# A change to a kernel

A Trainium2 kernel in raw Bass. Each change is traced through the code before it is run; then its result is given, and at the end why.

## The inputs

From the reference program:

~~~python
D_MODEL = 2048
BATCH = 1
SEQ = 256
DEPTH = 2
N_HEADS = 32
HEAD_DIM = 64
SWA_KV_HEADS = 4
SWA_WINDOW = 128
Q_BLOCK = 128
NSA_KV_HEADS = 4
CMP_LEN = 32
CMP_STRIDE = 16
CMP_HIDDEN = 512
SEL_LEN = 64
SEL_TOPK = 16
NSA_WINDOW = 512
D_FF = 5632
CONV_WIDTH = 3
RMS_EPS = 1e-6
MASK_VALUE = -1e30
FORCE_VALUE = 1e30
N_MIXERS = 2
N_SWA_LAYERS = (DEPTH + 1) // 2
N_NSA_LAYERS = DEPTH // 2
SWA_IN = N_HEADS * HEAD_DIM + 2 * SWA_KV_HEADS * HEAD_DIM
NSA_IN = N_HEADS * HEAD_DIM + 6 * NSA_KV_HEADS * HEAD_DIM + 3 * N_HEADS
F32 = jnp.float32
kernel_name = 'hybrid_swa_sink_nsa_convffn'
_drawn_inputs = setup_inputs
def setup_inputs(seed: int = 0) -> dict:
    key = jax.random.key(seed)
    ks = iter(jax.random.split(key, 32))
    def rnd(shape, scale):
        return jax.random.normal(next(ks), shape, jnp.float32) * scale
    HD = N_HEADS * HEAD_DIM
    return {
        'x': rnd((BATCH, SEQ, D_MODEL), 1.0),
        'norm_g': 1.0 + rnd((DEPTH, 4, D_MODEL), 0.02),
        'swa_w_in': rnd((N_SWA_LAYERS, D_MODEL, SWA_IN), D_MODEL ** -0.5),
        'swa_b_in': rnd((N_SWA_LAYERS, SWA_IN), 0.02),
        'swa_sinks': rnd((N_SWA_LAYERS, N_HEADS), 0.5),
        'swa_w_o': rnd((N_SWA_LAYERS, HD, D_MODEL), HD ** -0.5),
        'swa_b_o': rnd((N_SWA_LAYERS, D_MODEL), 0.02),
        'nsa_w_in': rnd((N_NSA_LAYERS, D_MODEL, NSA_IN), D_MODEL ** -0.5),
        'nsa_cmp_pe': rnd((N_NSA_LAYERS, 2, CMP_LEN, HEAD_DIM), 0.1),
        'nsa_cmp_w1': rnd((N_NSA_LAYERS, 2, CMP_LEN * HEAD_DIM, CMP_HIDDEN), (CMP_LEN * HEAD_DIM) ** -0.5),
        'nsa_cmp_b1': rnd((N_NSA_LAYERS, 2, CMP_HIDDEN), 0.02),
        'nsa_cmp_w2': rnd((N_NSA_LAYERS, 2, CMP_HIDDEN, HEAD_DIM), CMP_HIDDEN ** -0.5),
        'nsa_cmp_b2': rnd((N_NSA_LAYERS, 2, HEAD_DIM), 0.02),
        'nsa_w_o': rnd((N_NSA_LAYERS, HD, D_MODEL), HD ** -0.5),
        'ffn_w_gate': rnd((DEPTH, D_MODEL, D_FF), D_MODEL ** -0.5),
        'ffn_w_up': rnd((DEPTH, D_MODEL, D_FF), D_MODEL ** -0.5),
        'ffn_conv_w': rnd((DEPTH, CONV_WIDTH, D_FF), CONV_WIDTH ** -0.5),
        'ffn_conv_b': rnd((DEPTH, D_FF), 0.02),
        'ffn_w_down': rnd((DEPTH, D_FF, D_MODEL), D_FF ** -0.5),
    }
def setup_inputs(seed=0):
    import zlib
    import numpy as np
    out = dict(_drawn_inputs(seed))
    spreads = {}
    factors = {'nsa_cmp_b1': 6.862, 'nsa_cmp_b2': 4.131, 'ffn_conv_b': 3.557}
    for name, (base, spread) in spreads.items():
        noise = np.random.default_rng([zlib.crc32(name.encode()), seed]).standard_normal(out[name].shape)
        drawn = base * np.exp(spread * noise) if base else spread * noise
        out[name] = jnp.asarray(drawn.astype(out[name].dtype))
    for name, factor in factors.items():
        out[name] = (out[name] * factor).astype(out[name].dtype)
    return out
~~~

## The kernel

This version passes the check below. Parts that the changes do not touch are left out, as marked.

~~~python
from contextlib import ExitStack
import numpy as np
import concourse.bass as bass
from concourse import mybir
F32 = mybir.dt.float32
F32R = mybir.dt.float32r
ALU = mybir.AluOpType
ACT = mybir.ActivationFunctionType
P = 128
S = 256
D = 2048
F = 5632
# ... lines 13 to 19 left out
UT = UNIT // P
# ... lines 21 to 37 left out
KC1, KS1, KW1, WK1, WV1, Q1, O1, FF1, DN1 = 35, 36, 37, 38, 39, 40, 44, 48, 70
# ... lines 39 to 65 left out
    without = [b for base in (O0, DN0, O1, DN1) for b in range(base, base + 4)]
# ... lines 67 to 125 left out
def build_program(nc, x, gains, stream, b_in, b_o, sinks, conv, pe, b1, w2, b2k, b2v, w_gates, out):
    with ExitStack() as ctx:
# ... lines 128 to 171 left out
            hs = sb("hs", [KT, 2 * S], F32R, c)
        with ExitStack() as c:
            bo_rows = sb("bo_rows", [D], F32, c)
            gain_rows = sb("gain_rows", [D], F32, c)
# ... lines 176 to 250 left out
        half_ready, evacuated = sem("half_ready"), sem("evacuated")
# ... lines 252 to 260 left out
        x_ready, x_turned, h_hi_ready, h_ready = sem("x_ready"), sem("x_turned"), sem("h_hi_ready"), sem("h_ready")
        x_squared, y_squared, total_sq = sem("x_squared"), sem("y_squared"), sem("total_sq")
        root_ready, r_ready, diag_ready = sem("root_ready"), sem("r_ready"), sem("diag_ready")
        r_spread, rnorm_ready = sem("r_spread"), sem("rnorm_ready")
        y_first, y_scaled = sem("y_first"), sem("y_scaled")
# ... lines 266 to 327 left out
        def set_of(u):
            if u in (KV0, KC1):
# ... lines 330 to 389 left out
        def _(pool):
# ... lines 391 to 456 left out
            for layer in range(2):
                if layer == 1:
                    pool.wait_ge(chunk_used, first_chunk(KC1))
                    nc.gpsimd.memset(blocks[0][:, :, :, GROUPS * NC:HD].bitcast(F32), 0.0).then_inc(pads_ready, 1)
                    nc.gpsimd.memset(blocks[1][:, :, :, GROUPS * NC:HD].bitcast(F32), 0.0).then_inc(pads_ready, 1)
                bias_tables(layer)
                if layer == 1:
                    pool.wait_ge(gates_ready, 1)
                    pool.wait_ge(vc_rep_ready, 1)
                    mask_values(0)
                def normalize(m):
                    i, kind = pair_item(layer, m)
                    g = group_pair(layer, m)[0]
                    if kind == "cmp":
                        return
                    b, n = block_of(layer, m)
                    pool.wait_ge(recip_ready, items_through(layer, m))
                    pool.sem_inc(passed_pool, 1)
                    ends = (0, P, CAUSAL)
                    for h, s in enumerate(pair_heads(layer, m)):
                        i, kind = attention_items(layer)[s]
                        if kind == "swa":
                            e = probs[:, b % 2, n, h, :]
                            nc.gpsimd.tensor_tensor(e[:, P:S], e[:, P:S], e[:, S:CAUSAL], ALU.add).then_inc(rows_merged, 1)
                            nc.gpsimd.tensor_scalar(e[:, 0:P], e[:, 0:P], recip[:, n, h, 0:1], 1.0, ALU.mult, ALU.mult)
                            pool.wait_ge(rows_merged, 2 * m + h + 1)
                            nc.gpsimd.tensor_scalar(e[:, P:S], e[:, P:S], recip[:, n, h, 1:2], 1.0, ALU.mult,
                                                    ALU.mult).then_inc(probs_ready, 1)
                            continue
                        for t in range(TT):
                            e = probs[:, b % 2, n, h, ends[t]:ends[t + 1]]
                            r = recip[:, n, h, t:t + 1]
                            c = 3 * HPG * g + 3 * i + {"sel": 1, "win": 2}[kind]
                            ins = nc.gpsimd.tensor_scalar(e, e, r, gates[:, t, c:c + 1], ALU.mult, ALU.mult)
                        ins.then_inc(probs_ready, 1)
                def mask_turned(m):
                    n = m % 2
                    pool.wait_ge(turned_copied, items_through(layer, m))
                    nc.gpsimd.affine_select(out=turned[:, n, :, S:CAUSAL], in_=turned[:, n, :, P:S], compare_op=ALU.is_ge,
                                            fill=0.0, base=0, pattern=[[0, 2], [1, P]],
                                            channel_multiplier=-1).then_inc(turned_masked, 1)
                def next_bias(m):
                    g = group_pair(layer, m)[0]
                    if g == GROUPS - 1:
                        return
                    for h, s in enumerate(pair_heads(layer, m)):
                        i, kind = attention_items(layer)[s]
                        if kind == "sel":
                            continue
                        pool.wait_ge(scores_read, item(layer, m, h) + 1)
                        pool.sem_inc(passed_pool, 1)
                        t = bias_c[:].rearrange("p a b n -> p (a b n)") if kind == "cmp" else bias[:, i, :]
                        nc.gpsimd.tensor_scalar(t, t, 0.25, 1.0, ALU.mult, ALU.mult).then_inc(bias_ready, 1)
                for m in range(PAIRS[layer]):
                    normalize(m)
                    next_bias(m)
                    if layer == 0 and m > 0:
                        mask_turned(m - 1)
                    if layer == 1 and m > HPG and group_pair(layer, m)[1] == 2:
                        mask_values(group_pair(layer, m)[0])
                if layer == 0:
                    mask_turned(PAIRS[0] - 1)
                ff = FF0 if layer == 0 else FF1
                pool.wait_ge(chunk_used, first_chunk(ff))
                nc.gpsimd.tensor_copy(cw[:].rearrange("p a b -> p (a b)"), conv_sb[:, layer, 0, :]).then_inc(cw_ready, 1)
                with pool.Fori(1, NF) as f:
                    pool.wait_ge(conv_step, f * 3 + layer * 3 * NF)
                    nc.gpsimd.tensor_copy(cw[:].rearrange("p a b -> p (a b)"),
                                          conv_sb[:, layer, f, :]).then_inc(cw_ready, 1)
        @block.tensor
        def _(pe):
            mm = nc.tensor.matmul
            def chunk(c, last_c, g, slot, u, rhs, width, kt0, at, tile_before=None, spread=0, low_ready=0):
                w = width
                for j in range(CK):
                    first, final = c == 0 and j == 0, c == last_c and j == CK - 1
                    r = rhs(kt0 + j)
                    def high(t):
                        cols = slice(j * UNIT + t * P, j * UNIT + (t + 1) * P)
                        return mm(sets[set_of(u)][:, t, 0:2 * w], whi[:, slot, cols], r, start=first, stop=final)
                    def low(t):
                        cols = slice(j * UNIT + t * P, j * UNIT + (t + 1) * P)
                        return mm(sets[set_of(u)][:, t, w:2 * w], wlo[:, slot, cols], r[:, 0:w], start=False, stop=False)
                    if first and low_ready:
                        pe.wait_ge(lo_ready, g + 1)
# ... lines 542 to 547 stand in the diff
                            low(t)
                        pe.wait_ge(h_half, low_ready)
                        for t in range(UT):
                            mm(sets[set_of(u)][:, t, w:2 * w], whi[:, slot, t * P:(t + 1) * P], r[:, w:2 * w], start=False,
                               stop=False)
                        continue
                    for t in range(UT + 1):
                        if t < UT:
                            if tile_before and t % CK == 0:
                                tile_before(c * UT + j * CK + t // CK)
                            if c == 0 and j == 0 and at is not None:
                                pe.wait_ge(evacuated, at + t)
                            if c == 0 and j == 0 and t == UT - 1 and spread:
                                pe.wait_ge(rnorm_ready, spread + 1)
                            if j == 0 and t == 0:
                                pe.wait_ge(lo_ready, g + 1)
                        if final:
                            if t < UT:
                                low(t)
                            if t > 0:
                                last = high(t - 1)
                        else:
                            if t < UT:
                                high(t)
                            if t > 0:
                                last = low(t - 1)
                last.then_inc(chunk_used, 1)
            def unit(u, source, lp=None, width=S, waits=None, tile_before=None, after_chunk=None, spread=0, low_ready=0):
                n = CH
                v = before_in_set(u)
                more_g, more_e = (lp[0] * lp[1], lp[0] * lp[2]) if lp else (0, 0)
                at = None if v is None else more_e + (UT * v + 1)
                for c in range(n):
                    g0 = first_chunk(u) + c
                    if waits:
                        waits(c)
                    chunk(c, n - 1, more_g + g0, g0 % RING, u, lambda kt: source[:, kt, :], width, CK * c, at,
                          tile_before, spread, low_ready)
                    if after_chunk:
                        after_chunk(c)
            def token_chunk(u, k, source, c, g, tile_before=None):
                n = CHF if source is hid else CH
                if c == n - 1:
                    turns = [(j, t, i) for t in range(TT) for j in range(CK) for i in range(3)]
                else:
                    turns = [(j, t, i) for j in range(CK) for i in range(3) for t in range(TT)]
                for m, (j, t, i) in enumerate(turns):
                    kt = CK * c + j
                    cols = slice(j * UNIT, (j + 1) * UNIT)
                    if tile_before and m % 3 == 0:
                        tile_before(m // 3)
                    if kt == 0 and i == 0:
                        pe.wait_ge(evacuated, UT * (u if u == O1 else u - 1))
                    if m == 0:
                        pe.wait_ge(lo_ready, g + 1)
                    part = slice(S * (i == 2) + t * P, S * (i == 2) + (t + 1) * P)
                    w = wlo if i == 1 else whi
                    final = kt == CK * n - 1 and i == 2
                    ins = mm(sets[0][:, CK * (k % 2) + t, :], source[:, kt, part], w[:, g % RING, cols],
                             start=kt == 0 and i == 0, stop=final)
                    if final and t == 0:
                        ins.then_inc(y_first, 1)
                ins.then_inc(chunk_used, 1)
            def token_unit(u, k, source, waits=None):
                for c in range(CHF if source is hid else CH):
                    if waits:
                        waits(c)
                    token_chunk(u, k, source, c, first_chunk(u) + c)
            def output_pair(u, waits, before):
                for n, (k, c) in enumerate(PAIR_ORDER):
                    if (u, k, c) == (O1, 1, 0):
                        pe.wait_ge(scores_read, items_before(1, GROUPS - 1))
                    waits(c)
                    token_chunk(u + k, k, os_, c, first_chunk(u) + n,
                                (lambda tile, n=n: before(n * UT + tile)) if n * UT <= LAST_SLOT else None)
            def turn_x(n, c):
                if n == 0:
                    pe.wait_ge(x_in[c], 16)
                    if c >= 2:
                        pe.wait_ge(x_copied, c - 1)
                elif n < 4 and c == 0:
# ... lines 629 to 683 left out
            def q_chunk(u, c, g, banks, tile_before=None):
                slot = g % RING
                for j in range(CK):
# ... lines 687 to 692 left out
                    for n, (t, i) in enumerate(turns):
                        if tile_before and n % 6 == 0:
                            tile_before(c * UT + j * CK + n // 6)
                        if kt == 0 and n == 0:
                            if u in (Q0 + 1, KW1):
                                pe.wait_ge(rnorm_ready, 1 if u < KW1 else 3)
                            if u in (Q0 + 2, Q0 + 3):
                                pe.wait_ge(evacuated, UT * (u - 1))
                            if u in (Q1, Q1 + 1):
                                pe.wait_ge(evacuated, UT * ((KW1 if u == Q1 else KS1) + 1))
                        if kt == 0 and n in (0, 6) and u in (Q1 + 2, Q1 + 3):
                            pe.wait_ge(evacuated, UT * (u - 1) + (2 if n == 0 else 4))
# ... lines 705 to 720 left out
            def attention(layer, host):
# ... lines 722 to 727 left out
                def scores(m, n):
# ... lines 729 to 732 left out
                    elif m >= 1 and (n == 0 or g == GROUPS - 1):
# ... lines 734 to 736 left out
                    if kind == "cmp":
                        for p in range(HPG // 2):
                            pe.wait_ge(evacuated, UT * (q0 + g) + p + 1)
# ... lines 740 to 743 left out
                    if kind == "swa":
                        pe.wait_ge(evacuated, UT * (q0 + g) + i // 2 + 1)
# ... lines 746 to 839 left out
            def compress_chunk(u, c, g):
                n = u - WK1
                if c == 0:
                    pe.wait_ge(block_ready, n + 1)
                    pe.wait_ge(pads_ready, n + 1)
                    pe.wait_ge(evacuated, UT * (KC1 + 1))
# ... lines 846 to 860 left out
            def gate_products(c):
                o = sets[1][0:96, 1, :]
                if c == 0:
                    pe.wait_ge(wg_ready, 1)
                    pe.wait_ge(evacuated, UT * (KC1 + 1))
# ... lines 866 to 925 left out
            for layer in range(2):
# ... lines 927 to 935 left out
                else:
                    turn_x(n, 0)
                    unit(KC1, hs, waits=h_waits(n), tile_before=mid_chunk(n), low_ready=n)
# ... lines 939 to 962 left out
                def hid_waits(c):
                    if c % 2 == 0 and c // 2 >= NF - 2:
                        pe.wait_ge(hid_ready, NF * layer + c // 2 + 1)
                    elif c == 0:
# ... lines 967 to 984 left out
        def _(act):
# ... lines 986 to 1025 left out
            def square_x(n, q):
# ... lines 1027 to 1030 left out
                for t in range(TT):
                    if q > 0:
                        act.wait_ge(x_squared, 8 * n + 2 * (q - 1) + t + 1)
                    elif n > 0:
# ... lines 1035 to 1093 left out
            def y_evac(u, n, k):
                biased = O0 <= u < O0 + 4
                def evac():
                    for t in range(TT):
                        act.wait_ge(y_first if t == 0 else chunk_used, 4 * n + k + 1 if t == 0 else end_of(u))
                        src = sets[0][:, CK * (k % 2) + t, :]
                        if biased:
                            act.wait_ge(evacuated, UT * u + CK * (t + 1))
# ... lines 1102 to 1204 left out
            for layer in range(2):
# ... lines 1206 to 1208 left out
                else:
                    prenorm(2, 4, KC1)
                    def kc_evac():
# ... lines 1212 to 1215 left out
                        unit_first_half(KC1)
                    unit(KC1, kc_evac, done=CH)
# ... lines 1218 to 1263 left out
                def q_bias(u):
                    if layer == 1:
                        return
                    for t in range(UT):
                        act.wait_ge(prepared, 2)
                        act.wait_ge(q_scaled, UT * (u - Q0) + t + 1)
                        A(qg[:, t, :], qg[:, t, :], ACT.Identity,
                          bias=b_q[:, UT * (u - Q0) + t:UT * (u - Q0) + t + 1]).then_inc(evacuated, 1)
# ... lines 1272 to 1347 left out
        def _(dve):
# ... lines 1349 to 1368 left out
            def add_halves(u, dst, lp=None, scale=None, width=S):
                _, more_e = loop_terms(lp)
                st = set_of(u)
                for t in range(UT):
# ... lines 1373 to 1378 left out
                    ins.then_inc(evacuated, 1)
# ... lines 1380 to 1436 left out
                make_diag()
                split(first_chunk(Q0) + 1)
                split(first_chunk(Q0) + 2)
                add_halves(KV0, lambda t: (k_raw if t < 2 else v_raw)[:, 0, t % 2, :])
                split(first_chunk(Q0) + RING - 1)
            def after_q0_split(c):
                if c == RING:
                    spread_to_rnorm(0)
                if c == RING + 1:
                    times_r(KV0, k_raw[:, 0], 1)
                if c == RING + 2:
                    times_r(KV0, v_raw[:, 0], 2)
                if c == RING + 3:
                    dve.wait_ge(const_in, 16 * N_CONST)
                    V.tensor_scalar(b_q[:], b_in_sb[:, 0:16], -HD ** -0.5, None, ALU.mult).then_inc(prepared, 1)
                    V.tensor_scalar(neg_sinks[:], sinks_sb[:], -1.0, None, ALU.mult).then_inc(prepared, 1)
                if c == RING + 4:
                    dve.wait_ge(kv_biased, 2)
                    duplicate(0)
                if c == RING + 6:
                    dve.wait_ge(v_ready, 1)
                    V.tensor_tensor(v_nat[:, 0, 1, :], v_nat[:, 0, 1, :], v_nat[:, 0, 0, :], ALU.subtract).then_inc(v_parted, 1)
            def row_of_r(tiles):
                return rnorm[:].unsqueeze(1).to_broadcast([P, tiles, S])
            def scale_y(u, n, k, t):
                cols = slice(k * UNIT, (k + 1) * UNIT)
                gain = gain_rows[:, cols].rearrange("p (a f) -> p a f", a=CK)
                part = y[:, CK * k:CK * (k + 1), t, :]
                dve.wait_ge(y_squared, 8 * n + 2 * k + t + 1)
                if O0 <= u < O0 + 4:
                    V.tensor_tensor(part, part, gain, ALU.mult).then_inc(y_scaled, 1)
                    return
                V.tensor_tensor(part, sets[0][:, CK * (k % 2) + t, :].rearrange("p (a f) -> p a f", a=CK), gain,
                                ALU.mult).then_inc(evacuated, CK)
            def y_evac(u, n, k):
                def evac():
                    if k == 0:
                        dve.wait_ge(rows_in, 16 * (n + 1))
                        if u == O0:
                            dve.wait_ge(bo_in, 16)
                    if O0 <= u < O0 + 4:
                        bias_row = bo_rows[:, k * UNIT:(k + 1) * UNIT].rearrange("p (a f) -> p a f", a=CK)
                        for t in range(TT):
                            dve.wait_ge(y_first if t == 0 else chunk_used, 4 * n + k + 1 if t == 0 else end_of(u))
                            V.tensor_tensor(y[:, CK * k:CK * (k + 1), t, :],
                                            sets[0][:, CK * (k % 2) + t, :].rearrange("p (a f) -> p a f", a=CK), bias_row,
                                            ALU.add).then_inc(evacuated, CK)
                    for t in range(TT if k < 3 else 1):
                        scale_y(u, n, k, t)
                    if k == 2:
                        part_of_y(n)
                return evac
            def add_y(lo, hi, done, by, f=slice(0, FC)):
                for t in range(TT):
                    ins = V.scalar_tensor_tensor(x_sb[:, lo:hi, t, f], y[:, lo:hi, t, f], r_token[:, t:t + 1],
                                                 x_sb[:, lo:hi, t, f], ALU.mult, ALU.add)
                ins.then_inc(done, by)
            def norms(n, u_last, gain, u=None):
                if n == 0:
                    dve.wait_ge(y_scaled, 7)
                else:
                    dve.wait_ge(evacuated, UT * u_last + CK)
                def last_y():
                    scale_y(u_last, n, 3, 1)
                    if n == 0:
                        dve.wait_ge(y_scaled, 8)
                    else:
                        dve.wait_ge(evacuated, UT * (u_last + 1))
                if u is None:
                    for t in range(TT):
                        inverse_of_y(n, t)
                    make_diag()
                    for c in range(TURNED_SUMS, CH):
                        add_y(c, c + 1, x_ready, 1)
                        if c == 4:
                            last_y()
                    return
                g0 = first_chunk(u)
                for t in range(TT):
                    inverse_of_y(n, t)
# ... lines 1517 to 1528 stand in the diff
                low_of_h(n + 1, gain, 3)
                add_y(6, 8, x_ready, 2)
                split(g0 + 5)
                low_of_h(n + 1, gain, 4)
                split(g0 + 6)
                low_of_h(n + 1, gain, 5)
                split(g0 + 7)
                token_sum(sq_x, x_squared, 8 * (n + 2))
                low_of_h(n + 1, gain, 6)
                token_inverse(n + 1)
                make_diag()
                low_of_h(n + 1, gain, 7)
            def spread_to_rnorm(n):
                dve.wait_ge(r_spread, n + 1)
                if n == 0:
                    V.tensor_copy(post_rows[0:5 * KT, :], norm_banks[0][0:5 * KT, UT - 1, S:S + P]).then_inc(rows_turned, 1)
                V.tensor_copy(rnorm[:], norm_banks[n][:, UT - 1, 0:S]).then_inc(rnorm_ready, 1)
                dve.wait_ge(rnorm_ready, n + 1)
            def times_r(u, t, k):
                dve.wait_ge(evacuated, UT * (u + 1))
                V.tensor_tensor(t, t, row_of_r(t.shape[1]), ALU.mult).then_inc(summed, 1)
                dve.wait_ge(summed, k)
            def attention(layer, host):
                if layer == 0:
                    at = pair_steps()[host]
                else:
                    scoring = block_steps()[0][host]
                def add_bias(m, h):
                    g, n = group_pair(layer, m)
                    i, kind = attention_items(layer)[attention_pairs(layer)[n][h]]
                    b = 0 if kind == "cmp" else block_of(layer, m)[1]
                    dve.wait_ge(scores_ready, item(layer, m, h) + 1)
                    dve.wait_ge(bias_ready, bias_made(layer, g, i, kind))
                    if kind == "cmp":
                        if g > 0:
                            dve.wait_ge(probs_turned, items_before(layer, g - 1) + 1)
                        flat = probs_c[:].rearrange("p a b n -> p (a b n)")
                        V.tensor_tensor(flat, ps_scores[0][0][:, 0:TT * HPG * NP], bias_c[:].rearrange("p a b n -> p (a b n)"),
                                        ALU.add).then_inc(scores_read, 1)
                        dve.wait_ge(scores_read, item(layer, m, h) + 1)
                        V.tensor_reduce(low_c[:], probs_c[:], mybir.AxisListType.X, ALU.min).then_inc(cmp_step, 1)
                        dve.wait_ge(cmp_step, g * 6 + 1)
                        V.tensor_scalar(low_c[:], low_c[:], NO_KEY, None, ALU.min).then_inc(cmp_step, 1)
                        dve.wait_ge(cmp_step, g * 6 + 2)
                        V.tensor_tensor(probs_c[:], probs_c[:], low_c[:].unsqueeze(3).to_broadcast([P, TT, HPG, NP]),
                                        ALU.subtract).then_inc(cmp_step, 1)
                        return
                    dve.sem_inc(passed_dve, 1)
                    ends = (0, P, CAUSAL)
                    for t in range(TT):
                        cols = slice(ends[t], ends[t + 1])
                        ins = V.tensor_tensor_reduce(
                            out=scored[:, b, h, cols], in0=ps_scores[score_set(layer, g, b)][h][:, cols], in1=bias[:, i, cols], scale=1.0,
                            scalar=neg_sinks[:, g * HPG + i:g * HPG + i + 1] if kind == "swa" else NO_KEY,
                            op0=ALU.add, op1=ALU.min, accum_out=neg_max[:, b, h, t:t + 1])
                    ins.then_inc(scores_read, 1)
                def reciprocals(m):
                    g = group_pair(layer, m)[0]
                    i, kind = pair_item(layer, m)
                    dve.wait_ge(exp_ready, items_through(layer, m))
                    if kind == "cmp":
                        V.tensor_reduce(sum_c[:], probs_c[:], mybir.AxisListType.X, ALU.add).then_inc(cmp_step, 1)
                        dve.wait_ge(cmp_step, g * 6 + 4)
                        V.tensor_scalar(sum_c[:], sum_c[:], 1e-30, None, ALU.max).then_inc(cmp_step, 1)
                        dve.wait_ge(cmp_step, g * 6 + 5)
                        V.reciprocal(sum_c[:], sum_c[:]).then_inc(recip_ready, 1)
                        dve.wait_ge(recip_ready, items_through(layer, m))
                        gates_c = gates[:].rearrange("p t (h k) -> p t h k", k=3)[:, :, g * HPG:(g + 1) * HPG, 0]
                        V.tensor_tensor(sum_c[:], sum_c[:], gates_c, ALU.mult).then_inc(cmp_step, 1)
                        dve.wait_ge(cmp_step, g * 6 + 6)
                        V.tensor_tensor(probs_c[:], probs_c[:], sum_c[:].unsqueeze(3).to_broadcast([P, TT, HPG, NP]),
                                        ALU.mult).then_inc(cmp_probs, 1)
                        return
                    pair_block, b = block_of(layer, m)
                    if layer == 1 and pair_block > 0:
                        dve.wait_ge(probs_ready, scaled_item(layer, block_pairs(pair_block - 1)[b], -1) + 1)
                    if layer == 0 and m >= 2:
                        dve.wait_ge(probs_ready, scaled_item(layer, m - 2, -1) + 1)
                    tot = sums
                    if kind == "swa":
# ... lines 1609 to 1624 left out
                def pairs_step(tile):
                    for m, h in at[tile]:
# ... lines 1627 to 1632 left out
                        elif LAG + 1 <= m:
# ... lines 1634 to 1689 left out
            for layer in range(2):
# ... lines 1691 to 1693 left out
                else:
                    def kc_evac():
                        spread_to_rnorm(2)
                        add_halves(KC1, lambda t: kc_raw[:, t // 2, t % 2, :])
                    unit(KC1, kc_evac, done=CH)
                    times_r(KC1, kc_raw[:].rearrange("p a b s -> p (a b) s"), 3)
# ... lines 1700 to 1708 left out
                def read_kv(n):
                    dve.wait_ge(chunk_used, used_up((KS1, KW1)[n]))
                    for k, t in enumerate((k_raw, v_raw)):
                        V.tensor_tensor(t[:, n], sets[0][:, 2 * n + k, :].rearrange("p (f s) -> p f s", f=2), row_of_r(2),
                                        ALU.mult).then_inc(evacuated, 2)
                    dve.wait_ge(evacuated, UT * ((KS1, KW1)[n] + 1))
# ... lines 1715 to 1729 left out
                def q_evac(u):
                    g = u - q0
                    for half_unit in range(2):
# ... lines 1733 to 1740 left out
                        V.scalar_tensor_tensor(qg[:, 2 * half_unit:2 * half_unit + 2, :],
                                               bank.rearrange("p (t s) -> p t s", t=2), -HD ** -0.5, row_of_r(2),
                                               ALU.mult, ALU.mult).then_inc(evacuated if layer == 1 else q_scaled, 2)
                def mixed_splits():
                    for n in range(RING, len(MIXED) + RING):
# ... lines 1746 to 1760 left out
                        if n == freed_by(KW1):
                            read_kv(1)
                            dve.sem_inc(evacuated, 2 * UT)
# ... lines 1764 to 1781 left out
                def ffn_pair(ff, lp, f, first=False):
# ... lines 1783 to 1792 left out
                    dve.wait_ge(evacuated, more_e + UT * (ff + 1))
# ... lines 1794 to 1814 left out
                    dve.wait_ge(evacuated, more_e + UT * (ff + 2))
# ... lines 1816 to 1827 left out
                norms(n + 1, dn + 3, 4, KC1 if layer == 0 else None)
# ... lines 1829 to 1876 left out
~~~

## The check

Each version is built for the chip and then run in the instruction-level simulator with its race detector on. The run must end, and the outputs must be finite and agree with the reference within bounds. A version can fail by a data race, a semaphore race, a deadlock, NaN or inf, wrong values, a read of memory that it has not written, or a refusal by the build. The simulator fills memory that was never written with NaN and refuses most reads of bytes that still belong to an earlier tile.

## Change 1, to the kernel above

~~~diff
--- before.py
+++ after.py
@@ -542,6 +542,8 @@
                         for t in range(UT):
                             if t >= CK and set_of(u) == 0:
                                 pe.wait_ge(evacuated, UT * (u - 1) + CK * (t - 1))
+                            elif u == KC1:
+                                pe.wait_ge(evacuated, UT * (u - 1))
                             elif at is not None:
                                 pe.wait_ge(evacuated, at + t)
                             mm(sets[set_of(u)][:, t, 0:w], whi[:, slot, t * P:(t + 1) * P], r[:, 0:w], start=True, stop=False)
@@ -1517,12 +1519,15 @@
                     V.scalar_tensor_tensor(x_sb[:, 0, t, 0:P], y[:, 0, t, 0:P], r_token[:, t:t + 1], x_sb[:, 0, t, 0:P],
                                            ALU.mult, ALU.add).then_inc(x_half, 1)
                 add_y(0, 1, x_ready, 1, slice(P, FC))
-                last_y()
+                if n == 2:
+                    last_y()
                 low_of_h(n + 1, gain, 0)
                 add_y(1, 2, x_ready, 1)
                 add_y(2, 4, x_ready, 2)
                 low_of_h(n + 1, gain, 1)
                 split(g0 + 3)
+                if n < 2:
+                    last_y()
                 low_of_h(n + 1, gain, 2)
                 add_y(4, 6, x_ready, 2)
                 split(g0 + 4)
~~~

### Trace

1. The diff.
   - Hunk 1 (PE, first chunk under `low_ready`): `elif u == KC1` waits `evacuated >= UT*(u-1)` instead of `at + t`, before the first matmuls into the unit's four PSUM banks.
   - Hunk 2 (DVE, `norms`): for n = 0 and 1, `last_y()` moves from before `low_of_h(n+1, gain, 0)` to after `split(g0+3)`. n = 2 keeps its place. Touched: `y[:, 6:8, 1, :]`, set 0 bank 3, `gain_rows[1536:2048]`, `y_scaled`, `evacuated`.

2. Constants. `y` parts are `CK*k:CK*(k+1)`, and four units cover D = 2048, so UNIT = 512, UT = 4, CK = 2. Unit KC1 = 35 and unit 34 is the last down unit. Its `scale_y` for t = 0 takes `evacuated` from 136 to 138; `last_y` takes it to 140.

3. Does every reader of the moved result still follow it? `last_y` writes `y[:, 6:8, 1]`. The adds before its new place are `add_y(0,1)`, `add_y(1,2)`, `add_y(2,4)`; `add_y(6,8)` comes after. `last_y` ends with `dve.wait_ge(y_scaled, 8)` or `evacuated >= 140`, so completion is waited for, as the Trainium skill's VectorE page requires for a same-engine read after write. The t = 0 half was covered on entry by `y_scaled` 7 or `evacuated` 138.

4. n = 0, unit FF0: could the PE wait for something only the delayed `last_y` gives? For O0 units `scale_y` increments `y_scaled` and returns. `evacuated` comes from the bias additions in `y_evac`, before `norms`, and `last_y` reads only SBUF. The PE waits of UT*(u-1)+2 and +4 are met already, so there is no cycle.

5. n = 2, unit FF1: the `set_of(u) == 0` branch at t = 3 asks UT*(u-1)+4, which `last_y` supplies. Here `if n == 2` leaves it before `low_of_h`. Nothing changes.

6. n = 1, unit KC1: the DVE now needs turned x chunks 0 and 1 before reaching `last_y`. The PE calls `turn_x(n, 0)` first; the turn of chunk 1 hangs on `tile_before`, which the j = 0 branch skips by `continue`. A 140 demanded at j = 0 would therefore be a cycle. The new branch asks 136 for t = 0..3. The count is at least 138 when `norms` passes its first wait, so all four pass.

7. That holds only if KC1 is not in set 0, where t = 3 would take the first branch and ask 140. The return of `set_of` is left out. `gate_products` writes `sets[1][0:96, 1, :]` after `evacuated >= UT*(KC1+1)`, while KS1 and KW1 are read from `sets[0]`. These lines point to set 1. Down units use `sets[0]`, so count 136 lies past every FFN reader of set 1.

8. Can x turns now overwrite bank 3 of set 0 before `last_y` reads it? Chunk 0 was already released by `x_half` before the old `last_y`; chunk 1 is newly early. Its destination is left out. Two buffers are suggested by `pe.wait_ge(x_copied, c - 1)`, and `norm_banks[n][:, UT - 1, ...]` holds the spread r, so buffers in banks 0 and 1 fit, both free at 136. No printed line shows a write to bank 3 this early.

9. `hs` is allocated in a stack closed before `bo_rows` and `gain_rows`, so bytes may be shared. `hs` has 2 KiB per k-tile. With one base, `gain_rows` covers k-tiles 4..7, and `last_y` reads k-tile 7, in h chunk 3. `add_y(2, 4)` now releases x chunk 3 before that read. If the PE turns chunk c+1 in the middle of chunk c, as the name `mid_chunk` suggests, turn 3 needs h chunk 2, whose low part comes from `low_of_h(n+1, gain, 2)`, after `last_y` has finished. Chunk 2 itself touches k-tiles 4 and 5, not 7. The body of `mid_chunk` is left out.

10. Do the semaphores stay clean? The increments to 139/140 and to `y_scaled` 8 are the DVE's, in the same order. KC1's own increments come from `add_halves`, later in that queue. KW1's use of bank 3 waits `rnorm_ready` 3, set after `last_y`. `split(g0+3)` does not need `last_y` by any printed line.

11. Weighing: the likely cycle at KC1 is opened by the new 136 wait, and the consumer `add_y(6, 8)` stays behind `last_y`. The riskiest access is the late read of bank 3 and `gain_rows`; `low_of_h(n + 1, gain, 2)`, standing after it, closes the `gain_rows` part if turns run one chunk ahead. A race is the main alternative, and a deadlock is next. The forecast is a pass.

Verdict before the run: it passes the check (chance of passing: 71 in 100).

### Result

The version failed with a data race.

~~~text
RaceCondition: Single-core race (core 0)
WRITE(hs) without proper synchronization with prior op READ(gain_rows) which is DVE instruction #340, but this WRITE is only synchronized with DVE instructions through #338.
Prior Instruction I-12720 : DVE TensorTensor wait:S[y_squared]>=8 out=[dt.float32@y_set+3328:[[4096, 128], [512, 2], [1, 256]]] in=[dt.float32@y_set+3328:[[4096, 128], [512, 2], [1, 256]], dt.float32@gain_rows_set+1536:[[2048, 128], [1, 512]]] op=AluOpType.mult  update:S[y_scaled]++1
Current Instruction I-10228 : ACT Activation out=[dt.float32r@hs_set+3584:[[8192, 128], [1, 256]]] in=[dt.float32@set1_set+768:[[2048, 128], [1, 256]], 0, dt.float32@g_sb_set+39:[[128, 128], [1, 1]], 0] func=ActivationFunctionType.Copy  update:S[h_hi_ready]++1
~~~

## Trying a fix

The ACT Copy writes hs+3584, that is 7*512, the high half of k-tile 7. The unordered DVE read, #340, is `last_y` at n = 0 (`y_squared` >= 8) on gain_rows+1536. With `bo_rows` below `gain_rows` on the base of `hs`, both start at byte 14336. The Copy is ordered only behind DVE #338. K-tile 7 belongs to x chunk 3, which `add_y(2, 4, x_ready, 2)` releases. The change put `last_y` after that add, `low_of_h(n + 1, gain, 1)` and `split(g0 + 3)`, so PE and ACT can turn and store chunk 3 first. Step 9 names this release, but its guessed pace of turns gives no order. `last_y` must finish before the release; the place just before `add_y(2, 4)` supplies that for n = 0 and 1 and keeps it delayed.

~~~diff
--- before.py
+++ after.py
@@ -1524,9 +1524,9 @@
                 low_of_h(n + 1, gain, 0)
                 add_y(1, 2, x_ready, 1)
+                if n < 2:
+                    last_y()
                 add_y(2, 4, x_ready, 2)
                 low_of_h(n + 1, gain, 1)
                 split(g0 + 3)
-                if n < 2:
-                    last_y()
                 low_of_h(n + 1, gain, 2)
                 add_y(4, 6, x_ready, 2)
~~~

`last_y` ends with a wait for its own result, so the `x_ready` increment of `add_y(2, 4)` follows the `gain_rows` read, and the turn of chunk 3 must follow that add. Counts and totals stay the same. Chunks 0 and 1 touch only k-tiles 0 to 3. The remaining risk is at KC1: a left-out wait for 140, or an early write to bank 3 of set 0. Both look unlikely, so a pass is expected. Chance of passing: 85 in 100.

The patched version passed the check.

The run confirms the order and refutes neither the assumed stack layout nor the left-out x_ready wait of the turn, on which the try relied; the patched version was not run on a chip. The try's "must finish before the release" is stricter than the rule: the read needs only to be ordered before the write, and the message orders the write behind DVE #338, an instruction that is not printed. The patch cures the fault and gives up part of the delay: `last_y()` no longer runs behind `add_y(2, 4, x_ready, 2)`, `low_of_h(n + 1, gain, 1)` and `split(g0 + 3)`. Hunk 1 passed only together with the move, so it is not proven alone.

## Why change 1 failed

The rule is the message's: an overwrite of shared bytes must be ordered after the read of them. Before the change, `last_y()` stood ahead of `add_y(2, 4, x_ready, 2)` in the DVE queue and ended in a wait for its own result. The Trainium skill's architecture overview calls unsynced access by independent engines a real hazard, so a chip could multiply by overwritten gains (not run).

The trace in hindsight. Step 9 went wrong at its close. It had the overlap, k-tile 7, and the early release: "`add_y(2, 4)` now releases x chunk 3 before that read". It then assumed that turn 3 must wait for `low_of_h(n + 1, gain, 2)`, resting on the name `mid_chunk`, and step 11 took that as the closing line.

No printed wait ties ACT's write of chunk 3 to `last_y()` in the failing order. The release followed by an unprotected read was the finding.

Step 4 holds for the cycle that it checked at n = 0. The reported pair is also at n = 0, but it belongs to the overlap that step 9 treats.

Step 8 named only chunk 1 as newly early; chunks 2 and 3 were too. In the patched version chunk 1 alone is still released before `last_y()` where it was not before the change.

To carry over. When a read is moved later past a semaphore increment, list every write which that increment releases, to other buffers on the same bytes too, and find the wait or chain of waits that orders each overlapping one after the read.
